# A change to a kernel

A Trainium2 kernel in raw Bass. Each change is traced through the code before it is run; then its result is given, and at the end why.

## The inputs

From the reference program:

~~~python
D_MODEL = 1024
BATCH = 1
SEQ = 512
DEPTH = 2
N_MIXERS = 2
N_HEADS = 16
HEAD_DIM = D_MODEL // N_HEADS
Q_BLOCK = 128
SGU_CHUNK = 128
SGU_WIDTH = 2 * D_MODEL
SGU_GROUPS = 16
SGU_GROUP_DIM = SGU_WIDTH // SGU_GROUPS
FFN_HIDDEN = ((8 * D_MODEL // 3 + 255) // 256) * 256
N_ATTN_LAYERS = (DEPTH + 1) // 2
N_SGU_LAYERS = DEPTH // 2
NORM_EPS = 1e-6
LN_EPS = 1e-5
kernel_name = "fox_gmlp_interleaved_hybrid"
_drawn_inputs = setup_inputs
def setup_inputs(seed: int = 0) -> dict:
    key = jax.random.key(seed)
    ks = jax.random.split(key, 20)
    f32 = jnp.float32
    D = D_MODEL
    def nrm(k, shape, fan_in):
        return jax.random.normal(k, shape, f32) * (fan_in ** -0.5)
    def gain(k, shape):
        return 1.0 + 0.05 * jax.random.normal(k, shape, f32)
    x = jax.random.normal(ks[0], (BATCH, SEQ, D), f32)
    mixer_norm_w = gain(ks[1], (DEPTH, D))
    attn_w_in = nrm(ks[2], (N_ATTN_LAYERS, D, 3 * D + N_HEADS), D)
    attn_b_f = jax.random.uniform(ks[3], (N_ATTN_LAYERS, N_HEADS), f32, 1.0, 6.0)
    attn_w_out = nrm(ks[4], (N_ATTN_LAYERS, D, D), D)
    sgu_w_in = nrm(ks[5], (N_SGU_LAYERS, D, 2 * SGU_WIDTH), D)
    sgu_ln_g = gain(ks[6], (N_SGU_LAYERS, SGU_WIDTH))
    sgu_ln_b = 0.02 * jax.random.normal(ks[7], (N_SGU_LAYERS, SGU_WIDTH), f32)
    sgu_w_s = nrm(ks[8], (N_SGU_LAYERS, SGU_GROUPS, SGU_CHUNK, SGU_CHUNK), SGU_CHUNK)
    sgu_b_s = 1.0 + 0.1 * jax.random.normal(ks[9], (N_SGU_LAYERS, SGU_GROUPS, SGU_CHUNK), f32)
    sgu_w_out = nrm(ks[10], (N_SGU_LAYERS, SGU_WIDTH, D), SGU_WIDTH)
    ffn_norm_w = gain(ks[11], (DEPTH, D))
    ffn_w_in = nrm(ks[12], (DEPTH, D, 2 * FFN_HIDDEN), D)
    ffn_w_out = nrm(ks[13], (DEPTH, FFN_HIDDEN, D), FFN_HIDDEN)
    final_norm_w = gain(ks[14], (D,))
    return {"x": x, "mixer_norm_w": mixer_norm_w, "attn_w_in": attn_w_in,
            "attn_b_f": attn_b_f, "attn_w_out": attn_w_out, "sgu_w_in": sgu_w_in,
            "sgu_ln_g": sgu_ln_g, "sgu_ln_b": sgu_ln_b, "sgu_w_s": sgu_w_s,
            "sgu_b_s": sgu_b_s, "sgu_w_out": sgu_w_out, "ffn_norm_w": ffn_norm_w,
            "ffn_w_in": ffn_w_in, "ffn_w_out": ffn_w_out, "final_norm_w": final_norm_w}
def setup_inputs(seed=0):
    import zlib
    import numpy as np
    out = dict(_drawn_inputs(seed))
    spreads = {}
    factors = {'sgu_ln_g': 3.29, 'sgu_ln_b': 8.0}
    for name, (base, spread) in spreads.items():
        noise = np.random.default_rng([zlib.crc32(name.encode()), seed]).standard_normal(out[name].shape)
        drawn = base * np.exp(spread * noise) if base else spread * noise
        out[name] = __import__('jax').numpy.asarray(drawn.astype(out[name].dtype))
    for name, factor in factors.items():
        out[name] = (out[name] * factor).astype(out[name].dtype)
    return out
~~~

## The kernel

This version passes the check below. Parts that the changes do not touch are left out, as marked.

~~~python
from contextlib import ExitStack
import concourse.bass as bass
from concourse import mybir
F32 = mybir.dt.float32
F32R = mybir.dt.float32r
ALU = mybir.AluOpType
ACT = mybir.ActivationFunctionType
P = 128
T = 512
D = 1024
KD = D // P
TT = T // P
H = 16
HD = D // H
PAIRS = H // 2
STEPS = 2 * TT
G = 16
GW = 2 * D
F = 2816
KF = F // P
KG = GW // P
CW = 256
KC = 8
NORM_EPS = 1e-6
LN_EPS = 1e-5
MASKED = 3.0e38
HALF = (slice(0, HD), slice(HD, P))
PHASES = [("v", 4, 8), ("qk", 8, 16), ("ao", 4, 8), ("in0", 22, 44), ("out0", 12, 8),
          ("sv", 8, 16), ("su", 8, 16), ("so", 8, 8), ("in1", 22, 44), ("out1", 12, 8)]
CHUNK0, TILE0 = {}, {}
_c = _t = 0
for _name, _chunks, _tiles in PHASES:
    CHUNK0[_name], TILE0[_name] = _c, _t
    _c += _chunks
    _t += _tiles
CHUNKS = _c
RES0 = {"ao": 0, "out0": 8, "so": 16, "out1": 24}
NORM_ROW = {0: 0, 1: 16, 2: 8, 3: 24}
class Count:
    def __init__(self, sem):
        self.sem, self.n, self.turn = sem, 0, 0
    def inc(self, ins):
        ins.then_inc(self.sem, 1)
        self.n += 1
        return self.now()
    def now(self):
        return self.turn + self.n
class Loop:
    def __init__(self, eng, first, end, own=()):
        self.eng, self.first, self.end, self.own = eng, first, end, own
    def __enter__(self):
        self.fori = self.eng.Fori(self.first, self.end)
        self.i = self.fori.__enter__()
        self.start = [c.n for c, _ in self.own]
        for c, rise in self.own:
            c.turn = (self.i - self.first) * rise
        return self.i
    def __exit__(self, *a):
        out = self.fori.__exit__(*a)
        for (c, rise), n in zip(self.own, self.start):
            assert a[0] is not None or c.n - n == rise, (c.sem, c.n - n, rise)
            c.n, c.turn = n + rise * (self.end - self.first), 0
        return out
def ge(eng, sem, value):
    if not isinstance(value, int) or value > 0:
        eng.wait_ge(sem, value)
def wait_tile(eng, e, first_done, pair, w_used, chunk):
    if e == 0:
        eng.wait_ge(first_done, pair + 1)
    else:
        eng.wait_ge(w_used, chunk + 1)
def trunk_kernel(nc, x, mixer_norm_w, attn_w_in, attn_b_f, attn_w_out, sgu_w_in, sgu_ln_g, sgu_ln_b,
                 sgu_w_s, sgu_b_s, sgu_w_out, ffn_norm_w, ffn_w_in, ffn_w_out, final_norm_w, out):
    ctx = ExitStack()
    with ctx:
        top = [32 + nc.sbuf_base]
        def at(name, shape, dt, offset):
            return nc.alloc_sbuf_tensor_at(name, shape, dt, offset=offset)
        def place(name, shape, dt=F32):
            size = 4
            for s in shape[1:]:
                size *= s
            t = at(name, shape, dt, top[0])
            top[0] += -(-size // 32) * 32
            return t
        def sem(name):
            return ctx.enter_context(nc.semaphore(name))
# ... lines 88 to 92 left out
        xl = place("xl", [P, KD, T], F32R)
        raw = place("raw", [P, 2, KC, CW])
        wh = place("wh", [P, 2, KC, CW], F32R)
        wl = place("wl", [P, 2, KC, CW], F32R)
        tmp = place("tmp", [P, 4, T])
        rms = place("rms", [P, T])
# ... lines 99 to 111 left out
        V = place("V", [P, TT, D])
# ... lines 113 to 126 left out
        S = place("S", [P, 2, T])
        E = place("E", [P, 2, T])
        ET = place("ET", [P, 2, T])
# ... lines 130 to 158 left out
        c_dram = nc.dram_tensor("c_scratch", (H, T), F32).ap()
        bank = [ctx.enter_context(nc.psum_tensor(f"bank{b}", [P, T], F32)) for b in range(8)]
# ... lines 161 to 209 left out
        et_ready = sem("et_ready")
        pv_done = sem("pv_done")
        o_ready = sem("o_ready")
        o_turned = sem("o_turned")
        oh_done = sem("oh_done")
        ol_done = sem("ol_done")
# ... lines 216 to 241 left out
        w_view = {
            "v": attn_w_in[0].rearrange("(k p) n -> p k n", p=P),
            "qk": attn_w_in[0].rearrange("(k p) n -> p k n", p=P),
            "ao": attn_w_out[0].rearrange("(k p) n -> p k n", p=P),
            "in0": ffn_w_in[0].rearrange("(k p) n -> p k n", p=P),
# ... lines 247 to 253 left out
        def apart(eng):
            eng.sem_inc(passed[eng.engine], 1)
        block = ctx.enter_context(nc.Block())
        @block.sync
        def _(sp):
            for t in range(TT):
                sp.dma_start(x_tok[:, t, :], x[0, t * P:(t + 1) * P, :]).then_inc(x_loaded[t], 16)
            def load(slot, n, parts):
                ge(sp, w_lo, n - 1)
                for dst, src in parts:
                    sp.dma_start(dst, src).then_inc(w_loaded[slot], 16)
            def whole(phase, slot, n, col, k0=0, ks=KC):
                h = ks // 2
                load(slot, n, [(raw[:, slot, 0:h, :], w_view[phase][:, k0:k0 + h, bass.ds(col, CW)]),
                               (raw[:, slot, h:ks, :], w_view[phase][:, k0 + h:k0 + ks, bass.ds(col, CW)])])
# ... lines 269 to 274 left out
            def load_qk(p, slot):
                w = w_view["qk"]
                load(slot, CHUNK0["qk"] + p, [(raw[:, slot, :, 0:P], w[:, :, bass.ds(p * P, P)]),
                                              (raw[:, slot, :, P:CW], w[:, :, bass.ds(p * P + D, P)])])
            def load_c(p, slot):
                ge(sp, s_shifted, STEPS * (p - 1))
                sp.dma_start(c_bc[:, slot, :, :], c_dram[bass.ds(p * 2, 2), :].partition_broadcast(P))\
                    .then_inc(c_loaded[slot], 16)
# ... lines 283 to 289 left out
            with Loop(sp, 0, PAIRS // 2 - 1) as i:
                for b in range(2):
                    load_qk(i * 2 + (b + 2), b)
                    load_c(i * 2 + (b + 2), b)
            def stream(phase, turns, body, first=0):
                with Loop(sp, first, turns) as i:
                    body(i, CHUNK0[phase])
            def columns(phase, col0=0):
                def body(i, n0):
                    for b in range(2):
                        whole(phase, b, i * 2 + (n0 + b), i * (2 * CW) + (col0 + b * CW))
                return body
            def ffn_in(phase):
                def body(i, n0):
                    for b in range(2):
                        whole(phase, b, i * 2 + (n0 + b), i * CW + b * F)
                return body
            def deep(phase, cuts):
                def body(i, n0):
                    n = 0
                    for b in range(2):
                        k0 = 0
                        for ks in cuts:
                            whole(phase, n % 2, i * (2 * len(cuts)) + (n0 + n), i * (2 * CW) + b * CW, k0, ks)
                            k0 += ks
                            n += 1
                return body
# ... lines 317 to 323 left out
            def load_ln(c, slot):
                ge(sp, gated, 2 * (c - 1))
                for dst, src in ((gbc, sgu_ln_g[0:1, bass.ds(c * CW, CW)]), (bbc, sgu_ln_b[0:1, bass.ds(c * CW, CW)]),
                                 (sbc, sgu_b_s.rearrange("l g t -> l (g t)")[:, bass.ds(c * CW, CW)])):
                    sp.dma_start(dst[:, slot, :], src.partition_broadcast(P)).then_inc(ln_loaded[slot], 16)
# ... lines 329 to 346 left out
        def _(pool):
# ... lines 348 to 359 left out
            def clear_sum(norm):
                ge(pool, summed, norm - 1)
                step.inc(nc.gpsimd.memset(sqsum[:, :], 0.0))
                pool.wait_ge(pool_step, step.now())
            def add_square(r, slot):
                pool.wait_ge(sq_done, r + 1)
                ge(pool, sq_added, r)
                nc.gpsimd.tensor_tensor(sqsum[:, :], sqsum[:, :], sq[:, slot, :], ALU.add).then_inc(sq_added, 1)
            def sum_pass(name, norm):
                clear_sum(norm)
                for b in range(2):
                    add_square(RES0[name] + b, b)
                with Loop(pool, 1, KD // 2) as i:
                    for b in range(2):
                        add_square(i * 2 + (RES0[name] + b), b)
            def ffn(layer):
                with Loop(pool, 0, KF // 2) as i:
                    for b in range(2):
                        pool.wait_ge(silu_done, i * 2 + (layer * KF + b + 1))
                        nc.gpsimd.tensor_tensor(tmp[:, b, :], tmp[:, b, :], rms[:, :], ALU.mult).then_inc(gr_done, 1)
# ... lines 380 to 385 left out
            def gains(c, slot):
                pool.wait_ge(vc_done, (c + 1) * TT)
                pool.wait_ge(ln_loaded[slot], c * 24 + (48 - 24 * slot))
                for g in range(2):
                    v = vt[:, bass.ds(c * 2 + g, 1), :, :].rearrange("p a t d -> p (a t) d")
                    gain = gbc[:, slot, g * P:(g + 1) * P].unsqueeze(1).broadcast_to([P, TT, P])
                    bias = bbc[:, slot, g * P:(g + 1) * P].unsqueeze(1).broadcast_to([P, TT, P])
                    step.inc(nc.gpsimd.tensor_tensor(v, v, gain, ALU.mult))
                    pool.wait_ge(pool_step, step.now())
                    apart(pool)
                    nc.gpsimd.tensor_tensor(v, v, bias, ALU.add).then_inc(vn_done, 1)
# ... lines 397 to 405 left out
        def _(act):
            def upper(slot, n, ks=KC, parts=1):
                for _ in upper_parts(slot, n, ks, parts):
                    pass
            def upper_parts(slot, n, ks=KC, parts=1):
                act.wait_ge(w_loaded[slot], n * 16 + (32 - 16 * slot))
                ge(act, w_used, n - 1)
                for q in range(parts):
                    k0, k1 = ks * q // parts, ks * (q + 1) // parts
                    ins = nc.scalar.activation(wh[:, slot, k0:k1, :], raw[:, slot, k0:k1, :], ACT.Copy)
                    if q == parts - 1:
                        ins.then_inc(w_hi, 1)
                    yield
            def residual(name, k, slot, norm):
                r = k + RES0[name]
                act.wait_ge(tile_free, k + (TILE0[name] + 1))
                if norm < 4:
                    w = nw[:, bass.ds(k + NORM_ROW[norm], 1)]
                    nc.scalar.activation(xh[:, bass.ds(k, 1), :].rearrange("p a t -> p (a t)"),
                                         xT[:, bass.ds(k, 1), :].rearrange("p a t -> p (a t)"),
                                         ACT.Copy, scale=w).then_inc(xh_done, 1)
                ge(act, sq_added, r - 1)
                apart(act)
                nc.scalar.activation(sq[:, slot, :], xT[:, bass.ds(k, 1), :].rearrange("p a t -> p (a t)"),
                                     ACT.Square).then_inc(sq_done, 1)
            def norm_root(norm):
                act.wait_ge(mean_done, norm + 1)
                nc.scalar.activation(cols[:, 0, :], cols[:, 1, :], ACT.Sqrt).then_inc(std_done, 1)
            def norm_rows(n):
                act.wait_ge(spread, n + 1)
                nc.scalar.activation(rms[:, :], ps_s[0][:, :], ACT.Copy).then_inc(rms_done, 1)
# ... lines 437 to 469 left out
            def exps(p, s, b):
                i, n = s % TT, (s % TT + 1) * P
                S0 = p * STEPS + s
                act.wait_ge(s_shifted, S0 + 1)
                ge(act, et_done, S0 - 1)
                nc.scalar.activation(E[:, s % 2, 0:n], S[:, s % 2, 0:n], ACT.Exp, bias=smin[:, s % 2:s % 2 + 1],
                                     scale=-1.0, accum_out=rsum[:, b, s:s + 1]).then_inc(e_done, 1)
            def copy_turned(p, s):
                n = (s % TT + 1) * P
                S0 = p * STEPS + s
                act.wait_ge(et_done, S0 + 1)
                ge(act, pv_done, S0 - 1)
                nc.scalar.activation(ET[:, s % 2, 0:n], ps_t[:, 0:n], ACT.Copy).then_inc(et_ready, 1)
            def out_upper(p):
                act.wait_ge(o_turned, p + 1)
                nc.scalar.activation(oh[:, bass.ds(p, 1), :].rearrange("p a t -> p (a t)"), ps_t[:, :], ACT.Copy)\
                    .then_inc(oh_done, 1)
            def queries_upper(p, b):
                act.wait_ge(tile_free, p * 2 + (TILE0["qk"] + 1))
                for a in range(2):
                    r = HALF[a]
                    ins = nc.scalar.activation(q_both[r, b, a, :], tmp[r, 0, :], ACT.Copy)
                ins.then_inc(qh_done, 1)
            def keys_upper(p, a, b):
                act.wait_ge(tile_free, p * 2 + (TILE0["qk"] + 2))
                for half in HALF:
                    ins = nc.scalar.activation(k_both[half, b, a, :], tmp[HALF[a], 1, :], ACT.Copy)
                ins.then_inc(kh_done, 1)
            def attend(p, b, first, last):
                split = upper_parts(b, p + (CHUNK0["qk"] + 2), KC, 3)
                for s in range(STEPS):
                    if s == 6 and not first:
                        out_upper(p - 1)
                    if s == STEPS - 1 and not last:
                        keys_upper(p + 1, 0, 1 - b)
                    exps(p, s, b)
                    if s >= 1:
                        copy_turned(p, s - 1)
                    elif not first:
                        copy_turned(p - 1, STEPS - 1)
                    next(split, None)
                    if s == 3 and not last:
                        queries_upper(p + 1, 1 - b)
                if not last:
                    keys_upper(p + 1, 1, 1 - b)
                if last:
                    copy_turned(p, STEPS - 1)
                    out_upper(p)
# ... lines 518 to 525 left out
            def residual_pass(name, norm, cuts):
                per = 2 * len(cuts)
                def half(i):
                    for n in range(per):
                        if n % len(cuts) == len(cuts) - 1:
                            if name == "ao":
                                upper(n % 2, i * per + (CHUNK0[name] + n + 2))
                            for e in range(2):
                                k = i * 4 + (n // len(cuts) * 2 + e)
                                residual(name, k, e, norm)
                        size = cuts[(n + 2) % len(cuts)] if n + 2 < per else KC
                        if name != "ao":
                            upper(n % 2, i * per + (CHUNK0[name] + n + 2), size)
# ... lines 539 to 567 left out
                    upper(b, i * 2 + (CHUNK0["sv"] + b + 2))
            norm_rows(2)
            act.wait_ge(var_ready, 1)
            nc.scalar.activation(cols[:, 0, :], lncol[:, :, 1], ACT.Sqrt, bias=eps[:, 1:2]).then_inc(lnstd_done, 1)
            with Loop(act, 0, 4) as i:
                for b in range(2):
                    for e in range(2):
                        act.wait_ge(tile_free, i * 4 + (TILE0["su"] + 2 * b + e + 1))
                        nc.scalar.activation(tmp[:, e, :], tmp[:, e, :], ACT.Gelu).then_inc(u_done, 1)
                    upper(b, i * 2 + (CHUNK0["su"] + b + 2))
                    for e in range(2):
                        act.wait_ge(gated, i * 4 + (2 * b + e + 1))
                        nc.scalar.activation(gh[:, bass.ds(i * 4 + (2 * b + e), 1), :].rearrange("p a t -> p (a t)"),
                                             tmp[:, 2 + e, :], ACT.Copy).then_inc(gh_done, 1)
            residual_pass("so", 3, (8, 8))
            ffn_in("in1", 1, 3)
            for n in range(12):
                if n == 11:
                    nc.scalar.activation(cols[0:1, 2, 0:1], eps[0:1, 2:3], ACT.Sqrt)
                if n % 3 == 2:
                    for e in range(2):
                        k = n // 3 * 2 + e
                        residual("out1", k, e, 4)
                if n + 2 < 12:
                    upper(n % 2, CHUNK0["out1"] + n + 2, 6 if n % 3 == 0 else KC)
                if n == 0:
                    act.wait_ge(w_used, CHUNK0["out1"])
                    act.dma_start(fw[:, :], final_norm_w.rearrange("(a d) -> a d", a=1).partition_broadcast(P))\
                        .then_inc(fw_loaded, 16)
            norm_root(4)
            act.wait_ge(r_done, 5)
            act.wait_ge(y_copied, KD)
            for t in (1, 3):
                nc.scalar.activation(y[:, t, :], y[:, t, :], ACT.Copy, scale=rcol[:, t:t + 1]).then_inc(y_scaled_act, 1)
        @block.vector
        def _(dve):
            step = Count(dve_step)
            def chained(ins):
                dve.wait_ge(dve_step, step.inc(ins))
            def tile_of(buf, k):
                return buf[:, bass.ds(k, 1), :].rearrange("p a t -> p (a t)")
            def lower_parts(slot, n, ks=KC, parts=1):
                dve.wait_ge(w_hi, n + 1)
                ge(dve, w_used, n - 1)
                for q in range(parts):
                    k0, k1 = ks * q // parts, ks * (q + 1) // parts
                    ins = nc.vector.tensor_tensor(wl[:, slot, k0:k1, :], raw[:, slot, k0:k1, :],
                                                  wh[:, slot, k0:k1, :].bitcast(F32), ALU.subtract)
                    if q == parts - 1:
                        ins.then_inc(w_lo, 1)
                    yield
            def lower(slot, n, ks=KC):
                for _ in lower_parts(slot, n, ks):
                    pass
            def input_lower(r, k, norm):
                dve.wait_ge(xh_done, r + (KD + 1))
                nc.vector.scalar_tensor_tensor(out=tile_of(xl, k), in0=tile_of(xT, k),
                                               scalar=nw[:, bass.ds(k + NORM_ROW[norm], 1)],
                                               in1=tile_of(xh, k).bitcast(F32), op0=ALU.mult,
                                               op1=ALU.subtract).then_inc(xl_done, 1)
            def newton(out_, mean, root, r, t):
                chained(nc.vector.reciprocal(r, root))
                chained(nc.vector.tensor_tensor(t, r, r, ALU.mult))
                chained(nc.vector.tensor_tensor(t, t, mean, ALU.mult))
                chained(nc.vector.tensor_scalar(t, t, -0.5, 1.5, ALU.mult, ALU.add))
                return nc.vector.tensor_tensor(out_, r, t, ALU.mult)
            def norm_scale(norm):
                if norm > 0:
                    dve.wait_ge(summed, norm)
                else:
                    dve.wait_ge(xsq_done, TT)
                ins = nc.vector.tensor_scalar(cols[:, 1, :], ps_s[1][:, 0:TT] if norm > 0 else xsq[:, :], 1.0 / D,
                                              NORM_EPS, ALU.mult, ALU.add)
                if norm == 4:
                    chained(ins)
                    dve.wait_ge(summed, 5)
                    ins = nc.vector.scalar_tensor_tensor(out=cols[:, 1, :], in0=ps_s[0][:, 0:TT], scalar=1.0 / D,
                                                         in1=cols[:, 1, :], op0=ALU.mult, op1=ALU.add)
                ins.then_inc(mean_done, 1)
                dve.wait_ge(std_done, norm + 1)
                newton(rcol[:, :], cols[:, 1, :], cols[:, 0, :], cols[:, 2, :], cols[:, 3, :]).then_inc(r_done, 1)
                dve.wait_ge(r_done, norm + 1)
            dve.wait_ge(consts, 6)
            dve.wait_ge(nw_turned, 1)
            nc.vector.tensor_copy(nw[:, :], bank[0][:, 0:32]).then_inc(nw_ready, 1)
            dve.wait_ge(nw_ready, 1)
            norm_scale(0)
            lower(0, 0)
            for k in range(KD):
                dve.wait_ge(xh_done, k + 1)
                if k == 0:
                    nc.vector.tensor_copy(xT[:, k, :], bank[k][:, :])
                nc.vector.scalar_tensor_tensor(out=xl[:, k, :], in0=bank[k][:, :], scalar=nw[:, k:k + 1],
                                               in1=xh[:, k, :].bitcast(F32), op0=ALU.mult,
                                               op1=ALU.subtract).then_inc(xl_done, 1)
            lower(1, 1)
            dve.wait_ge(wf_hi, 1)
            nc.vector.tensor_tensor(wfl[:, :, :], wf[:, :, :], wfh[:, :, :].bitcast(F32), ALU.subtract)\
                .then_inc(wf_lo, 1)
            def values(c, m):
                for t in range(TT):
                    if t % 2 == 0:
                        wait_tile(dve, t // 2, first_done, m // 2, w_used, c)
                    ins = nc.vector.tensor_scalar(V[:, t, c * CW:(c + 1) * CW],
                                                  dense[(m + t // 2) % 4][:, t % 2 * CW:(t % 2 + 1) * CW],
                                                  rcol[:, t:t + 1], None, ALU.mult)
                    if t % 2 == 1:
                        ins.then_inc(tile_free, 1)
            ones_row = ones[0:H, 0:1].broadcast_to([H, T])
            for c in range(4):
                values(c, TILE0["v"] + 2 * c)
                lower(c % 2, c + 2)
                if c == 1:
                    dve.wait_ge(f_done, 1)
                    dve.wait_ge(rms_done, 1)
                    chained(nc.vector.tensor_tensor(fz[:, :], ps_o[0:H, :], rms[0:H, :], ALU.mult))
                    chained(nc.vector.tensor_scalar(fz[:, :], fz[:, :], bf[:, 0:1], None, ALU.add))
                    nc.vector.scalar_tensor_tensor(out=fa[:, :], in0=fz[:, :], scalar=-1.0, in1=fz[:, :],
                                                   op0=ALU.mult, op1=ALU.max).then_inc(fz_done, 1)
                if c == 2:
                    dve.wait_ge(fe_done, 2)
                    chained(nc.vector.scalar_tensor_tensor(out=fz[:, :], in0=fz[:, :], scalar=0.0, in1=fa[:, :],
                                                           op0=ALU.min, op1=ALU.subtract))
                    nc.vector.tensor_tensor_scan(cT[:, :], ones_row, fz[:, :], 0.0, ALU.mult, ALU.add)\
                        .then_inc(c_ready, 1)
            def queries(p, b):
                dve.wait_ge(first_done, p + (TILE0["qk"] // 2 + 1))
                nc.vector.scalar_tensor_tensor(out=tmp[:, 0, :], in0=dense[2 * b][:, :], scalar=-(HD ** -0.5),
                                               in1=rms[:, :], op0=ALU.mult, op1=ALU.mult)\
                    .then_inc(tile_free, 1)
            def keys(p, b):
                dve.wait_ge(w_used, p + (CHUNK0["qk"] + 1))
                nc.vector.tensor_tensor(tmp[:, 1, :], dense[2 * b + 1][:, :], rms[:, :], ALU.mult)\
                    .then_inc(tile_free, 1)
            def queries_lower(p, b):
                dve.wait_ge(qh_done, p + 1)
                for a in range(2):
                    r, other = HALF[a], HALF[1 - a]
                    nc.vector.tensor_tensor(q_both[other, b, a, :], tmp[r, 0, :], q_both[r, b, a, :].bitcast(F32),
                                            ALU.subtract)
            def keys_lower(p, a, b):
                dve.wait_ge(kh_done, p * 2 + (a + 1))
                r = HALF[a]
                nc.vector.tensor_tensor(k_low[r, b, :], tmp[r, 1, :], k_both[r, b, a, :].bitcast(F32),
                                        ALU.subtract).then_inc(kl_done, 1)
            def shift(p, s, b):
                i, n = s % TT, (s % TT + 1) * P
                S0 = p * STEPS + s
                dve.wait_ge(s_done, S0 + 1)
                if s == 0:
                    dve.wait_ge(c_loaded[b], p * 8 + (16 - 8 * b))
                ge(dve, e_done, S0 - 1)
                apart(dve)
                nc.vector.tensor_tensor_reduce(S[:, s % 2, 0:n], ps_s[s % 2][:, 0:n], c_bc[:, b, s // TT, 0:n],
                                               1.0, 3.4e38, ALU.add, ALU.min, smin[:, s % 2:s % 2 + 1])\
                    .then_inc(s_shifted, 1)
            def normalised(p, a, b):
                dve.wait_ge(e_done, p * STEPS + (a + 1) * TT)
                chained(nc.vector.reciprocal(rinv[:, b, :], rsum[:, b, a * TT:(a + 1) * TT]))
                dve.wait_ge(pv_done, p * STEPS + (a + 1) * TT)
                nc.vector.tensor_tensor(o_tok[:, :, a * HD:(a + 1) * HD],
                                        ps_o[:, a * TT * HD:(a + 1) * TT * HD].rearrange("p (i d) -> p i d", d=HD),
                                        rinv[:, b, :].unsqueeze(2).broadcast_to([P, TT, HD]), ALU.mult)\
                    .then_inc(o_ready, 1)
            def out_lower(p):
                dve.wait_ge(oh_done, p + 1)
                nc.vector.tensor_tensor(tile_of(ol, p), ps_t[:, :], tile_of(oh, p).bitcast(F32), ALU.subtract)\
                    .then_inc(ol_done, 1)
            def attend(p, b, first, last):
                split = lower_parts(b, p + (CHUNK0["qk"] + 2), KC, TT)
                for s in range(STEPS):
                    if s == 6 and not first:
                        out_lower(p - 1)
                    shift(p, s, b)
                    if s == 2 and not first:
                        normalised(p - 1, 1, 1 - b)
                    if s == 3 and not last:
                        queries(p + 1, 1 - b)
                    if s == 6:
                        normalised(p, 0, b)
                    if s in (3, 4, 5, 7):
                        next(split)
                    if s == 4 and not last:
                        queries_lower(p + 1, 1 - b)
                    if s == 6 and not last:
                        keys(p + 1, 1 - b)
                if not last:
                    for a in range(2):
                        keys_lower(p + 1, a, 1 - b)
                else:
                    normalised(p, 1, b)
                    out_lower(p)
            queries(0, 0)
            keys(0, 0)
            queries_lower(0, 0)
            for a in range(2):
                keys_lower(0, a, 0)
            attend(0, 0, True, False)
            with Loop(dve, 0, PAIRS // 2 - 1, own=[(step, 4)]) as i:
                attend(i * 2 + 1, 1, False, False)
                attend(i * 2 + 2, 0, False, False)
            attend(PAIRS - 1, 1, False, True)
            def gained(name, k, e, bank_, pair, chunk):
                wait_tile(dve, e, first_done, pair + TILE0[name] // 2, w_used, chunk + CHUNK0[name])
                nc.vector.tensor_tensor(tile_of(xT, k), tile_of(xT, k), dense[bank_][:, :], ALU.add)\
                    .then_inc(tile_free, 1)
            def residual_pass(name, norm, cuts):
                per = 2 * len(cuts)
                with Loop(dve, 0, 2) as i:
                    for n in range(per):
                        if n % len(cuts) == len(cuts) - 1:
                            for e in range(2):
                                t = n // len(cuts) * 2 + e
                                gained(name, i * 4 + t, e, t, i * 2 + t // 2, i * per + n)
                                if name != "ao":
                                    input_lower(i * 4 + (t + RES0[name]), i * 4 + t, norm)
                        size = cuts[(n + 2) % len(cuts)] if n + 2 < per else KC
                        lower(n % 2, i * per + (CHUNK0[name] + n + 2), size)
                        if name == "ao":
                            for k in range(2 * n, 2 * n + 2):
                                input_lower(i * 4 + (k + RES0[name]), i * 4 + k, norm)
            def ffn_in(name, layer, norm):
                norm_scale(norm)
                dve.wait_ge(rms_done, norm + 1)
                with Loop(dve, 0, KF // 2) as j:
                    for e in range(2):
                        wait_tile(dve, e, first_done, j * 2 + TILE0[name] // 2, w_used, j * 2 + CHUNK0[name])
                        nc.vector.tensor_tensor(tmp[:, e, :], dense[e][:, :], rms[:, :], ALU.mult)\
                            .then_inc(tile_free, 1)
                    lower(0, j * 2 + (CHUNK0[name] + 2))
                    for e in range(2):
                        wait_tile(dve, e, first_done, j * 2 + (TILE0[name] // 2 + 1), w_used,
                                  j * 2 + (CHUNK0[name] + 1))
                        dve.wait_ge(gr_done, j * 2 + (layer * KF + e + 1))
                        nc.vector.tensor_tensor(tmp[:, 2 + e, :], dense[2 + e][:, :], tmp[:, e, :], ALU.mult)\
                            .then_inc(tile_free, 1)
                    for e in range(2):
                        dve.wait_ge(ah_done, j * 2 + (layer * KF + e + 1))
                        nc.vector.tensor_tensor(tile_of(al, j * 2 + e), tmp[:, 2 + e, :],
                                                tile_of(ah, j * 2 + e).bitcast(F32), ALU.subtract)\
                            .then_inc(al_done, 1)
                    lower(1, j * 2 + (CHUNK0[name] + 3))
            residual_pass("ao", 1, (8,))
            ffn_in("in0", 0, 1)
            residual_pass("out0", 2, (8, 8, 6))
            norm_scale(2)
            def gate_v(i, turned):
                for b in range(2):
                    for t in range(TT):
                        if t % 2 == 0:
                            wait_tile(dve, t // 2, first_done, i * 2 + (TILE0["sv"] // 2 + b), w_used,
                                      i * 2 + (CHUNK0["sv"] + b))
                        ins = nc.vector.tensor_scalar(
                            vt[:, bass.ds(i * 4 + 2 * b, 2), t, :],
                            dense[2 * b + t // 2][:, t % 2 * CW:(t % 2 + 1) * CW].rearrange("p (g d) -> p g d", d=P),
                            rcol[:, t:t + 1], None, ALU.mult)
                        if t % 2 == 1:
                            ins.then_inc(tile_free, 1)
                    for t in range(TT):
                        dve.wait_ge(vg_done, i * (2 * TT) + (b * TT + t + 1))
                        ins = nc.vector.bn_stats(stats[:, t, bass.ds(i * 2 + b, 1), :].rearrange("p a s -> p (a s)"),
                                                 vt[:, bass.ds(i * 4 + 2 * b, 2), t, :])
                    ins.then_inc(stats_done, 1)
                    lower(b, i * 2 + (CHUNK0["sv"] + b + 2))
                    if turned:
                        for q in range(2 * b, 2 * b + 2):
                            dve.wait_ge(ws_turned, q + 1)
                            nc.vector.tensor_copy(wsT[:, 4 * q:4 * q + 4, :],
                                                  bank[6 + q % 2].rearrange("p (g t) -> p g t", t=P))\
                                .then_inc(ws_ready, 1)
            with Loop(dve, 0, 3) as i:
                gate_v(i, False)
            gate_v(3, True)
            dve.wait_ge(stats_done, 8)
            for t in range(TT):
                ins = nc.vector.bn_aggr(lncol[:, t, :], stats[:, t, :, :].rearrange("p c s -> p (c s)"))
            ins.then_inc(var_ready, 1)
            dve.wait_ge(var_ready, 1)
            chained(nc.vector.tensor_scalar(cols[:, 1, :], lncol[:, :, 1], LN_EPS, None, ALU.add))
            dve.wait_ge(lnstd_done, 1)
            chained(newton(rstd[:, :], cols[:, 1, :], cols[:, 0, :], cols[:, 2, :], cols[:, 3, :]))
            def centred(c):
                for t in range(TT):
                    v = vt[:, bass.ds(c * 2, 2), t, :]
                    nc.vector.tensor_scalar(v, v, lncol[:, t, 0:1], rstd[:, t:t + 1], ALU.subtract, ALU.mult)\
                        .then_inc(vc_done, 1)
            def gate(c, b, ahead):
                for e in range(2):
                    wait_tile(dve, e, first_done, c + TILE0["su"] // 2, w_used, c + CHUNK0["su"])
                    nc.vector.tensor_tensor(tmp[:, e, :], dense[2 * b + e][:, :], rms[:, :], ALU.mult)\
                        .then_inc(tile_free, 1)
                if ahead:
                    centred(c + 1)
                lower(b, c + (CHUNK0["su"] + 2))
                dve.wait_ge(ln_loaded[b], c * 24 + (48 - 24 * b))
                ge(dve, gl_done, c * 2)
                for e in range(2):
                    dve.wait_ge(mixed, c * 2 + (e + 1))
                    t = tmp[:, 2 + e, :].rearrange("p (c t) -> p c t", t=P)
                    nc.vector.tensor_tensor(t, ps_s[e].rearrange("p (c t) -> p c t", t=P),
                                            sbc[:, b, e * P:(e + 1) * P].unsqueeze(1).broadcast_to([P, TT, P]),
                                            ALU.add).then_inc(mix_read, 1)
                for e in range(2):
                    dve.wait_ge(mix_read, c * 2 + (e + 1))
                    dve.wait_ge(u_done, c * 2 + (e + 1))
                    nc.vector.tensor_tensor(tmp[:, 2 + e, :], tmp[:, 2 + e, :], tmp[:, e, :], ALU.mult)\
                        .then_inc(gated, 1)
                for e in range(2):
                    dve.wait_ge(gh_done, c * 2 + (e + 1))
                    nc.vector.tensor_tensor(tile_of(gl, c * 2 + e), tmp[:, 2 + e, :],
                                            tile_of(gh, c * 2 + e).bitcast(F32), ALU.subtract).then_inc(gl_done, 1)
            centred(0)
            gate(0, 0, True)
            gate(1, 1, True)
            with Loop(dve, 1, 3) as i:
                gate(i * 2, 0, True)
                gate(i * 2 + 1, 1, True)
            gate(6, 0, True)
            gate(7, 1, False)
            residual_pass("so", 3, (8, 8))
            ffn_in("in1", 1, 3)
            def result(k):
                dve.wait_ge(y_turned, k + 1)
                nc.vector.tensor_tensor(y[:, :, k * P:(k + 1) * P], bank[4 + k % 4].rearrange("p (t d) -> p t d", d=P),
                                        fw[:, k * P:(k + 1) * P].unsqueeze(1).broadcast_to([P, TT, P]), ALU.mult)\
                    .then_inc(y_copied, 1)
            for n in range(12):
                if n % 3 == 2:
                    if n == 5:
                        dve.wait_ge(fw_loaded, 16)
                    if n > 2:
                        for e in range(2):
                            result(n // 3 * 2 - 2 + e)
                    for e in range(2):
                        k = n // 3 * 2 + e
                        gained("out1", k, e, k % 4, k // 2, n)
                if n + 2 < 12:
                    lower(n % 2, CHUNK0["out1"] + n + 2, 6 if n % 3 == 0 else KC)
            result(KD - 2)
            result(KD - 1)
            norm_scale(4)
# ... lines 909 to 913 left out
        def _(pe):
            def product(out_, a, b, start, stop):
                nc.tensor.matmul(out_, a[0], b[1], start=start, stop=False)
                nc.tensor.matmul(out_, a[1], b[0], start=False, stop=False)
                return nc.tensor.matmul(out_, a[0], b[0], start=False, stop=stop)
            def w(slot, k, c0, c1):
                return wh[:, slot, k, c0:c1], wl[:, slot, k, c0:c1]
            def by_features(m, b, slot, e, ks, hi, lo, k0=0, first=True, last=True, ready=None):
                if first:
                    ge(pe, tile_free, m - 3)
                for k in range(ks):
                    if ready is not None:
                        pe.wait_ge(ready[0], ready[1] + k0 + k + 1)
                    ins = product(dense[b][:, :], w(slot, k, e * P, (e + 1) * P), (hi[:, k0 + k, :], lo[:, k0 + k, :]),
                                  first and k == 0, last and k == ks - 1)
                if last and e == 0:
                    ins.then_inc(first_done, 1)
                return ins
            def by_tokens(m, b, slot, ready=None, second=None):
                for t in range(TT):
                    if second and t == 2:
                        pe.wait_ge(*second)
                    if t % 2 == 0:
                        ge(pe, tile_free, m + (t // 2 - 3))
                    for k in range(KD):
                        if ready is not None and t == 0:
                            pe.wait_ge(ready[0], ready[1] + k + 1)
                        ins = product(dense[b + t // 2][:, t % 2 * CW:(t % 2 + 1) * CW],
# ... lines 942 to 946 left out
            def chunk_ready(n):
                pe.wait_ge(w_lo, n + 1)
            def norm_sums(norm):
                pe.wait_ge(sq_added, KD * norm)
                for t in range(TT):
                    ins = nc.tensor.matmul(ps_s[1][:, t:t + 1], sqsum[:, t * P:(t + 1) * P], ones[:, 0:1],
                                           start=True, stop=True)
                ins.then_inc(summed, 1)
            def norm_spread(norm):
                pe.wait_ge(r_done, norm + 1)
                for t in range(TT):
                    ins = nc.tensor.matmul(ps_s[0][:, t * P:(t + 1) * P], rcol[:, t:t + 1].broadcast_to([P, P]),
                                           ident[:, :], start=True, stop=True)
                ins.then_inc(spread, 1)
# ... lines 961 to 984 left out
            def qk_part(p, b, part):
                e, q = part // TT, part % TT
                m = p * 2 + (TILE0["qk"] + e)
                if part == 0:
                    chunk_ready(p + CHUNK0["qk"])
                if q == 0:
                    ge(pe, tile_free, m - 3)
                for k in range(2 * q, 2 * q + 2):
                    ins = product(dense[2 * b + e][:, :], w(b, k, e * P, (e + 1) * P), (xh[:, k, :], xl[:, k, :]),
                                  k == 0, k == KD - 1)
                if q == TT - 1:
                    ins.then_inc((first_done, w_used)[e], 1)
            def scores(p, s, b):
                a, i, n = s // TT, s % TT, (s % TT + 1) * P
                S0 = p * STEPS + s
                if i == 0:
                    pe.wait_ge(kl_done, p * 2 + (a + 1))
                ge(pe, s_shifted, S0 - 1)
                r = slice(a * HD, (a + 1) * HD)
                nc.tensor.matmul(ps_s[s % 2][:, 0:n], q_both[:, b, a, i * P:(i + 1) * P], k_both[:, b, a, 0:n],
# ... lines 1005 to 1009 left out
            def turn(p, s, after_out=False):
                S0 = p * STEPS + s
                pe.wait_ge(e_done, S0 + 1)
                if after_out:
                    pe.wait_ge(ol_done, p)
                ge(pe, et_ready, S0)
                for j in range(s % TT + 1):
                    ins = nc.tensor.transpose(ps_t[:, j * P:(j + 1) * P], E[:, s % 2, j * P:(j + 1) * P], ident[:, :])
                ins.then_inc(et_done, 1)
            def weigh(p, s):
                a, i = s // TT, s % TT
                S0 = p * STEPS + s
                pe.wait_ge(et_ready, S0 + 1)
                ge(pe, o_ready, p * 2 + a)
                for j in range(i + 1):
                    ins = nc.tensor.matmul(ps_o[:, s * HD:(s + 1) * HD], ET[:, s % 2, j * P:(j + 1) * P],
                                           V[:, j, bass.ds(p * P + a * HD, HD)], start=(j == 0), stop=(j == i))
                ins.then_inc(pv_done, 1)
            def turn_out(p, S1):
                pe.wait_ge(o_ready, p * 2 + 2)
                pe.wait_ge(et_ready, S1)
                for t in range(TT):
                    ins = nc.tensor.transpose(ps_t[:, t * P:(t + 1) * P], o_tok[:, t, :], ident[:, :])
                ins.then_inc(o_turned, 1)
            def attend(p, b, first, last):
                for s in range(STEPS):
                    if s >= 3:
                        weigh(p, s - 3)
                    elif not first:
                        weigh(p - 1, s + STEPS - 3)
                    if s == 0 and not last:
                        qk_part(p + 1, 1 - b, 0)
                    if s == 6 and not first:
                        turn_out(p - 1, p * STEPS + 5)
                    scores(p, s, b)
                    if not last and s < STEPS - 1:
                        qk_part(p + 1, 1 - b, s + 1)
                    elif last and s < STEPS - 1:
                        out_part(0, 2 * s, 2 * s + 2)
                    if s >= 1:
                        turn(p, s - 1, s == 6 and not first)
                    elif not first:
                        turn(p - 1, STEPS - 1)
            def out_part(c, first, end):
                n = CHUNK0["ao"] + c
                for u in range(first, end):
                    k, e = u // 2, u % 2
                    if u == 0:
                        chunk_ready(n)
                    if k == 0:
                        ge(pe, tile_free, TILE0["ao"] + 2 * c + e - 3)
                    pe.wait_ge(ol_done, k + 1)
                    ins = product(dense[2 * c + e][:, :], w(c, k, e * P, (e + 1) * P), (oh[:, k, :], ol[:, k, :]),
# ... lines 1063 to 1083 left out
            def residual_pass(name, cuts, hi, lo, ready, i, after_first=None):
                per = 2 * len(cuts)
                n = 0
                for b in range(2):
                    k0 = 0
                    for q, ks in enumerate(cuts):
# ... lines 1090 to 1093 left out
                        ins.then_inc(w_used, 1)
                        if n == 0 and after_first:
                            after_first()
                        k0 += ks
                        n += 1
            def ffn_in_chunk(name, j, half, ready=None, between=None):
                chunk_ready(j * 2 + (CHUNK0[name] + half))
                for e in range(2):
                    if e == 1 and between:
                        between()
                    ins = by_features(j * 4 + (TILE0[name] + 2 * half + e), 2 * half + e, half, e, KC, xh, xl,
                                      ready=ready if e == 0 else None)
                ins.then_inc(w_used, 1)
            def ffn_in(name, norm):
                ffn_in_chunk(name, 0, 0, (xl_done, KD * norm), lambda: norm_sums(norm))
                norm_spread(norm)
                ffn_in_chunk(name, 0, 1)
                with Loop(pe, 1, KF // 2) as j:
                    ffn_in_chunk(name, j, 0)
                    ffn_in_chunk(name, j, 1)
# ... lines 1114 to 1117 left out
            def gate_v(c, b, ready=None):
                chunk_ready(c + CHUNK0["sv"])
                by_tokens(c * 2 + TILE0["sv"], 2 * b, b, ready).then_inc(w_used, 1)
# ... lines 1121 to 1128 left out
            for c in (6, 7):
                gate_v(c, c - 6)
                for q in range(2 * (c - 6), 2 * (c - 6) + 2):
                    ge(pe, ws_ready, q - 1)
                    for g in range(4):
                        ins = nc.tensor.transpose(bank[6 + q % 2][:, g * P:(g + 1) * P], ws[:, 4 * q + g, :],
                                                  ident[:, :])
                    ins.then_inc(ws_turned, 1)
            def gate_u(c, b):
                chunk_ready(c + CHUNK0["su"])
                for e in range(2):
                    ins = by_features(c * 2 + (TILE0["su"] + e), 2 * b + e, b, e, KC, xh, xl)
                ins.then_inc(w_used, 1)
            def mix(c):
                for e in range(2):
                    pe.wait_ge(vn_done, c * 2 + (e + 1))
                    ge(pe, mix_read, c * 2 + (e - 1))
                    for t in range(TT):
                        ins = nc.tensor.matmul(ps_s[e][:, t * P:(t + 1) * P], vt[:, c * 2 + e, t, :],
                                               wsT[:, c * 2 + e, :], start=True, stop=True)
                    ins.then_inc(mixed, 1)
# ... lines 1150 to 1157 left out
            def turn_back(k):
                pe.wait_ge(tile_free, TILE0["out1"] + k + 1)
                ge(pe, y_copied, k - 3)
                for t in range(TT):
                    ins = nc.tensor.transpose(bank[4 + k % 4][:, t * P:(t + 1) * P], xT[:, k, t * P:(t + 1) * P],
                                              ident[:, :])
                ins.then_inc(y_turned, 1)
            for i in range(2):
                for b in range(2):
                    k0 = 0
                    for q, ks in enumerate((8, 8, 6)):
                        n = 6 * i + 3 * b + q
                        chunk_ready(CHUNK0["out1"] + n)
                        for e in range(2):
# ... lines 1172 to 1174 left out
                            if e == 1:
                                ins.then_inc(w_used, 1)
                            if q == 1 and 4 * i + 2 * b >= 2:
                                turn_back(4 * i + 2 * b - 2 + e)
                        k0 += ks
# ... lines 1180 to 1189 left out
_INPUTS = ["x", "mixer_norm_w", "attn_w_in", "attn_b_f", "attn_w_out", "sgu_w_in", "sgu_ln_g", "sgu_ln_b",
           "sgu_w_s", "sgu_b_s", "sgu_w_out", "ffn_norm_w", "ffn_w_in", "ffn_w_out", "final_norm_w"]
def kernel(**inputs):
# ... lines 1193 to 1197 left out
    for name in _INPUTS:
        a = np.ascontiguousarray(inputs[name])
        arrays[f"in_{name}"] = a
        args.append(nc.dram_tensor(f"in_{name}", a.shape, mybir.dt.from_np(a.dtype), kind="ExternalInput").ap())
    shape = arrays["in_x"].shape
    args.append(nc.dram_tensor("trunk_out", shape, F32, kind="ExternalOutput").ap())
# ... lines 1204 to 1207 left out
~~~

## The check

Each version is built for the chip and then run in the instruction-level simulator with its race detector on. The run must end, and the outputs must be finite and agree with the reference within bounds. A version can fail by a data race, a semaphore race, a deadlock, NaN or inf, wrong values, a read of memory that it has not written, or a refusal by the build. The simulator fills memory that was never written with NaN and refuses most reads of bytes that still belong to an earlier tile.

## Change 1, to the kernel above

~~~diff
--- before.py
+++ after.py
@@ -725,6 +725,8 @@
                 dve.wait_ge(e_done, p * STEPS + (a + 1) * TT)
                 chained(nc.vector.reciprocal(rinv[:, b, :], rsum[:, b, a * TT:(a + 1) * TT]))
                 dve.wait_ge(pv_done, p * STEPS + (a + 1) * TT)
+                if a == 0:
+                    ge(dve, o_turned, p)
                 nc.vector.tensor_tensor(o_tok[:, :, a * HD:(a + 1) * HD],
                                         ps_o[:, a * TT * HD:(a + 1) * TT * HD].rearrange("p (i d) -> p i d", d=HD),
                                         rinv[:, b, :].unsqueeze(2).broadcast_to([P, TT, HD]), ALU.mult)\
@@ -734,18 +736,18 @@
                 nc.vector.tensor_tensor(tile_of(ol, p), ps_t[:, :], tile_of(oh, p).bitcast(F32), ALU.subtract)\
                     .then_inc(ol_done, 1)
             def attend(p, b, first, last):
-                split = lower_parts(b, p + (CHUNK0["qk"] + 2), KC, TT)
+                split = lower_parts(b, p + (CHUNK0["qk"] + 2), KC, 3)
                 for s in range(STEPS):
-                    if s == 6 and not first:
-                        out_lower(p - 1)
+                    if s == 6:
+                        normalised(p, 0, b)
+                        if not first:
+                            out_lower(p - 1)
                     shift(p, s, b)
                     if s == 2 and not first:
                         normalised(p - 1, 1, 1 - b)
                     if s == 3 and not last:
                         queries(p + 1, 1 - b)
-                    if s == 6:
-                        normalised(p, 0, b)
-                    if s in (3, 4, 5, 7):
+                    if s in (3, 4, 5):
                         next(split)
                     if s == 4 and not last:
                         queries_lower(p + 1, 1 - b)
~~~

### Trace

1. The diff, hunk by hunk.
   - `normalised`: for `a == 0`, a new `ge(dve, o_turned, p)` before the write of `o_tok`.
   - `attend`: `lower_parts` is cut into 3 parts, not `TT` = 4; `next(split)` runs at s = 3, 4, 5, not 3, 4, 5, 7. It touches `wl`, `raw`, `wh`, `w_lo`.
   - `attend`: `normalised(p, 0, b)` moves from after `shift(p, 6, b)` to before `out_lower(p - 1)`. It touches `o_tok`, `ps_o`, `rsum`, `rinv`, `o_ready`.

2. Does the moved write overtake the reader of `o_tok`? `turn_out(p - 1)` reads all of `o_tok[:, t, :]` and its last transpose increments `o_turned` to p. Formerly `out_lower(p - 1)` came first, with `dve.wait_ge(oh_done, p)`, which follows `act.wait_ge(o_turned, p)`. The new wait asks for `o_turned >= p` directly. At p = 0, `ge` skips it, and there is no earlier reader. In the loop, p = `i * 2 + 1` or `i * 2 + 2` is not an int, so the wait is emitted; at p = 7 it asks for 7. The increment sits on the last transpose, and the Trainium skill's TensorE page says matmuls complete in program order, so the whole read is covered. For `a == 1` the write of p comes later on the vector queue, behind this same wait.

3. Can the earlier position form a cycle? Take p = 1, s = 6. The vector engine waits `e_done >= 12`, `pv_done >= 12`, `o_turned >= 1`.
   - `pv_done` 12 comes from `weigh(1, 3)`, first in TensorE's s = 6. It needs `et_ready >= 12` (`copy_turned(1, 3)`, ScalarE s = 4) and `o_ready >= 2` (`normalised(0, 1)`, vector s = 2).
   - `turn_out(0, 13)` is next: `o_ready >= 2` and `et_ready >= 13`, from `copy_turned(1, 4)` at ScalarE s = 5, behind `exps(1, 5)`, which needs `shift(1, 5)`, issued before the moved block.
   - TensorE s = 5 needs at most `s_shifted >= 12` for `scores(1, 5)`.
   
   None of these needs vector work from s = 6.

4. After the moved block, `o_ready` is 3. `out_lower(0)` waits `oh_done >= 1`; ScalarE runs `out_upper(0)` at the head of s = 6, needing only `o_turned >= 1`. TensorE's `scores(1, 6)` needs `s_shifted >= 13`, already supplied by `shift(1, 5)`. Then `turn(1, 5, True)` gets `ol_done >= 1`, and `shift(1, 6)` gets `s_done >= 15`. At s = 7, `weigh(1, 4)` finds `o_ready >= 3`. The chain advances.

5. First and last trips. At p = 0 only `pv_done >= 4` and `e_done >= 4` are needed, from `weigh(0, 3)` and `exps(0, 3)`. At p = 7, s = 6, TensorE runs `turn_out(6, 61)`, then `scores(7, 6)`, then `out_part(0, 12, 14)`, whose k = 6 waits `ol_done >= 7`. `out_lower(6)` supplies it after `normalised(7, 0)`, which depends only on the earlier `weigh` and `turn_out`. Parts of `scores` and `out_part` are left out; the printed waits suffice here.

6. Is a PSUM bank shared at the new moment? `normalised` reads `ps_o` columns 0 to 255. The next writer, `weigh(p, 4)`, waits `o_ready >= 2p + 1`, so it follows. Meanwhile ScalarE reads `ps_t`, and `out_lower` still follows it through `oh_done`. The bank aliases are left out; the names keep scores, turns and outputs apart.

7. Do three parts cover the chunk? Cuts of 8: 0–2, 2–5, 5–8. The third `next`, at s = 5, emits q = 2 and `ins.then_inc(w_lo, 1)` before its yield, so the increment is not lost. The first waits `w_hi >= n + 1`, given by ScalarE's third part at s = 2. `w_used >= n - 1` guards the old `wl` slot. `w_lo` only rises sooner, after raw has been read by in-order vector work, and loads gate on its completed increment.

8. Same-engine data: `rinv[:, b, :]` is still followed by the `chained` wait before use; the other parity uses the other slot. `rsum[:, b, 0:4]` is complete at `e_done >= 8p + 4`. Each `attend` still makes two chained steps, so `own=[(step, 4)]` balances per two heads pairs. `o_turned` is never cleared, so a second waiter is harmless.

9. Forecast: a pass. The riskiest access is the earlier write of `o_tok`'s first half against `turn_out(p - 1)`; `ge(dve, o_turned, p)` closes it, and no cycle was found through that wait.

Verdict before the run: it passes the check (chance of passing: 95 in 100).

### Result

The version passed the check.

## Why change 1 passed

A near version failed with a data race:

~~~text
RaceCondition: Single-core race (core 0)
WRITE(o_tok_85) without proper synchronization with prior op READ(o_tok_85) which is PE instruction #687, but this WRITE is only synchronized with PE instructions through #686.
Prior Instruction I-4594 :  PE Matmult wait:S[et_ready]>=R[PE_tmp_4573] out=[dt.float32@bank6_set:[[512, 128], [1, 128]]] in=[dt.float32@ident_59_set:[[128, 128], [1, 128]], dt.float32@o_tok_85_set:[[512, 128], [1, 128]]] start_tensor_calc=True stop_tensor_calc=True is_transpose=True tile_size=(128, 128) tile_position=(0, 0) 
[cut]
~~~

From that version to this one:

~~~diff
--- before.py
+++ after.py
@@ -726,4 +726,6 @@
                 chained(nc.vector.reciprocal(rinv[:, b, :], rsum[:, b, a * TT:(a + 1) * TT]))
                 dve.wait_ge(pv_done, p * STEPS + (a + 1) * TT)
+                if a == 0:
+                    ge(dve, o_turned, p)
                 nc.vector.tensor_tensor(o_tok[:, :, a * HD:(a + 1) * HD],
                                         ps_o[:, a * TT * HD:(a + 1) * TT * HD].rearrange("p (i d) -> p i d", d=HD),
~~~

The easiest break is the half of `o_tok` that `normalised(p, 0, b)` writes. At s = 6 TensorE runs `weigh(p, 3)`, then `turn_out(p - 1, ...)`, whose transposes read `o_tok[:, t, :]`. The change puts the write before `out_lower(p - 1)`. It thereby loses the order given by `dve.wait_ge(oh_done, p + 1)`, which ScalarE's `out_upper` reaches only after `o_turned`.

`pv_done` at `p * STEPS + 4` proves only that `weigh(p, 3)` has ended, not the transposes after it.

The near version lacks `ge(dve, o_turned, p)`. Its message says the write of `o_tok` is synchronized with PE instructions only through #686, while #687 reads `o_tok`. The prior instruction is a transpose that waits on `et_ready`, so #687 is likely the first transpose of `turn_out` and #686 the last matmul of `weigh(p, 3)`; the write's id is cut. The rule, from the message, is that the write must be synchronized with that read.

The added wait asks for p turns. The increment sits on the last transpose, and the Trainium skill's TensorE page says matmuls complete in program order, so all four reads are covered. No cycle follows, because `turn_out` needs only `o_ready` from vector s = 2 and `et_ready` from ScalarE s = 5.

On a chip. No chip run of this version is shown, and a pass in the simulator leaves that open.

The trace in hindsight. Step 2 decided it, by the cause that the near version confirms; steps 3 to 5 closed the deadlock.

Step 4 is false in "needs `s_shifted >= 13`, already supplied by `shift(1, 5)`": `shift(1, 4)` raises it to 13 and `shift(1, 5)` to 14.

Step 5 is false in "depends only on the earlier `weigh` and `turn_out`": `normalised(7, 0)` also waits `e_done >= 60`, though `weigh(7, 3)` already implies it.

Step 8 is false in "Each `attend` still makes two chained steps": `attend(0)` makes one, `attend(7)` three; the two in the loop make two each, which gives the 4.

Step 6 rested on left-out bank aliases, and step 5 on the printed parts of `scores` and `out_part`; the pass settles both for the simulator.

To carry over. When a buffer's write moves ahead of a call whose wait indirectly ordered it after another engine's read, check that a wait that proves that reader's completion, directly or indirectly, replaces it, and that the reader needs nothing issued after the new wait.
